# A change to a kernel

A Trainium2 kernel in raw Bass for eight cores. Each change is traced through the code before it is run; then its result is given, and at the end why.

## The inputs

From the reference program:

~~~python
D_MODEL = 2048
BATCH = 4
SEQ = 2048
DEPTH = 1
D_MIX = D_MODEL
D_RET = D_MIX // 2
D_S5 = D_MIX - D_RET
RET_HEADS = 4
RET_HEAD_DIM = D_RET // RET_HEADS
RET_CHUNK = 128
S5_GROUP = 16
S5_GROUPS = D_S5 // S5_GROUP
S5_STATE = 64
S5_DT_MIN = 0.001
S5_DT_MAX = 0.1
D_FF = -(-8 * D_MODEL // (3 * 256)) * 256
N_PROJ = 4 * D_RET + D_S5
ROPE_BASE = 10000.0
EPS = 1e-6
def setup_inputs(seed: int = 0) -> dict:
    key = jax.random.key(seed)
    ks = jax.random.split(key, 24)
    f32 = jnp.float32
    def nrm(k, shape, scale):
        return jax.random.normal(k, shape, f32) * scale
    n_idx = jnp.arange(S5_STATE, dtype=f32)
    x = nrm(ks[0], (BATCH, SEQ, D_MODEL), 1.0)
    c = nrm(ks[1], (BATCH, D_MODEL), 1.0)
    w_ada = nrm(ks[2], (DEPTH, D_MODEL, 6 * D_MODEL), D_MODEL ** -0.5)
    b_ada = nrm(ks[3], (DEPTH, 6 * D_MODEL), 0.01)
    norm1_w = 1.0 + nrm(ks[4], (DEPTH, D_MODEL), 0.02)
    w_in = nrm(ks[5], (DEPTH, D_MODEL, N_PROJ), D_MODEL ** -0.5)
    ret_norm_w = 1.0 + nrm(ks[6], (DEPTH, D_RET), 0.02)
    s5_a_re = -0.5 + nrm(ks[7], (DEPTH, S5_GROUPS, S5_STATE), 0.01)
    s5_a_im = math.pi * n_idx + nrm(ks[8], (DEPTH, S5_GROUPS, S5_STATE), 0.01)
    s5_log_step = jax.random.uniform(ks[9], (DEPTH, S5_GROUPS), f32,
                                     math.log(S5_DT_MIN), math.log(S5_DT_MAX))
    s5_b_re = nrm(ks[10], (DEPTH, S5_GROUPS, S5_STATE, S5_GROUP), (2 * S5_GROUP) ** -0.5)
    s5_b_im = nrm(ks[11], (DEPTH, S5_GROUPS, S5_STATE, S5_GROUP), (2 * S5_GROUP) ** -0.5)
    s5_c_re = nrm(ks[12], (DEPTH, S5_GROUPS, S5_GROUP, S5_STATE), 0.5)
    s5_c_im = nrm(ks[13], (DEPTH, S5_GROUPS, S5_GROUP, S5_STATE), 0.5)
    s5_d = nrm(ks[14], (DEPTH, S5_GROUPS, S5_GROUP), 1.0)
    w_glu = nrm(ks[15], (DEPTH, D_S5, D_S5), D_S5 ** -0.5)
    b_glu = nrm(ks[16], (DEPTH, D_S5), 0.01)
    w_out = nrm(ks[17], (DEPTH, D_MIX, D_MODEL), D_MIX ** -0.5)
    norm2_w = 1.0 + nrm(ks[18], (DEPTH, D_MODEL), 0.02)
    w_gate_up = nrm(ks[19], (DEPTH, D_MODEL, 2 * D_FF), D_MODEL ** -0.5)
    w_down = nrm(ks[20], (DEPTH, D_FF, D_MODEL), D_FF ** -0.5)
    final_norm_w = 1.0 + nrm(ks[21], (D_MODEL,), 0.02)
    return {'x': x, 'c': c, 'w_ada': w_ada, 'b_ada': b_ada, 'norm1_w': norm1_w,
            'w_in': w_in, 'ret_norm_w': ret_norm_w,
            's5_a_re': s5_a_re, 's5_a_im': s5_a_im, 's5_log_step': s5_log_step,
            's5_b_re': s5_b_re, 's5_b_im': s5_b_im, 's5_c_re': s5_c_re, 's5_c_im': s5_c_im,
            's5_d': s5_d, 'w_glu': w_glu, 'b_glu': b_glu, 'w_out': w_out,
            'norm2_w': norm2_w, 'w_gate_up': w_gate_up, 'w_down': w_down,
            'final_norm_w': final_norm_w}
~~~

## The kernel

This version passes the check below. Parts that the changes do not touch are left out, as marked.

~~~python
import collections
import numpy as np
import concourse.bass as bass
import concourse.mybir as mybir
from concourse.bass_utils import run_bass_kernel_spmd
F32 = mybir.dt.float32
BF16 = mybir.dt.bfloat16
AF = mybir.ActivationFunctionType
ALU = mybir.AluOpType
AX = mybir.AxisListType
D = 2048
NT = 1024
# ... lines 13 to 19 left out
RING = [("A", a) for a in range(8)] + [
    ("U", 0), ("A", 8), ("KV", 0), ("A", 9), ("KV", 1), ("A", 10), ("U", 1), ("A", 11), ("KV", 2), ("A", 12), ("KV", 3), ("A", 13),
    ("QK", 0), ("A", 14), ("VG", 0), ("A", 15), ("GLU", 0), ("A", 16), ("QK", 1), ("A", 17), ("VG", 1), ("A", 18),
    ("QK", 2), ("A", 19), ("VG", 2), ("A", 20), ("QK", 3), ("A", 21), ("VG", 3), ("A", 22), ("A", 23),
    ("WO", 0), ("WO", 1), ("WO", 2), ("WO", 3)]
SLOT = {tile: q for q, tile in enumerate(RING)}
class Names:
    pass
def declare(nc):
# ... lines 29 to 31 left out
    d.xm = din("xm", [NT, D]); d.xp = din("xp", [NP, D])
    d.pmask = din("pmask", [128, 1]); d.cT = din("cT", [128, 16])
    d.w_ada = din("w_ada", [24, 128, 8192]); d.b_ada = din("b_ada", [1, 6 * D]); d.b_adaT = din("b_adaT", [128, 96])
    d.n1w = din("n1w", [128, 16]); d.n2w = din("n2w", [128, 16]); d.fnw = din("fnw", [1, D])
# ... lines 36 to 44 left out
    d.ident = din("ident", [128, 128]); d.tri = din("tri", [128, 128])
# ... lines 46 to 50 left out
    d.out = nc.dram_tensor("out", [NT, D], F32, kind="ExternalOutput").ap()
# ... lines 52 to 55 left out
class Map:
    def __init__(self, nc, base):
        self.nc, self.at = nc, base
    def __call__(self, name, shape, dt=F32):
        n = int(np.prod(shape[1:])) * (2 if dt == BF16 else 4)
        off = self.at
        self.at = off + -(-n // 32) * 32
        assert self.at <= 229344, (name, self.at)
        return self.nc.alloc_sbuf_tensor_at(name, list(shape), dt, offset=off)
def place(nc):
    t = Names()
    m = Map(nc, 16512)
    t.identb = m("identb", [128, 128], BF16)
    t.a2 = m("a2", [128, 16]); t.sh2 = m("sh2", [128, 16])
    t.ssq = m("ssq", [128, 16]); t.rstd = m("rstd", [128, 16])
# ... lines 71 to 79 left out
    t.cT = m("cT_sb", [128, 16]); t.condb = m("condb", [128, 16], BF16)
# ... lines 81 to 83 left out
    t.crep = m("crep", [128, 16, 128], BF16)
    zone = m.at
    t.hp = m("hp", [128, 16, NP], BF16); t.hm = m("hm", [128, 16, NT], BF16)
    ring = m.at
    t.ring = [m(f"ring{i}", [128, 8192], BF16) for i in range(3)]
# ... lines 89 to 94 left out
    m = Map(nc, x)
    t.xs = [m(f"xs{i}", [128, D]) for i in range(2)]; t.xn = [m(f"xn{i}", [128, D], BF16) for i in range(2)]
    t.junk = m("junk", [128, D], BF16)
    assert m.at <= y
    m = Map(nc, y)
    t.Are, t.Aim, t.dtt, t.ar, t.ph, t.cre, t.cim, t.tA, t.tB, t.tC, t.tD = [m("s5_" + n, [128, 32]) for n in "Are Aim dtt ar ph cre cim tA tB tC tD".split()]
    t.E = m("s5_E", [128, 17, 32])
    vb = m.at
    t.eA, t.eF, t.mag, t.PWre, t.PWim = [m("s5_" + n, [128, 17, 32]) for n in "eA eF mag PWre PWim".split()]
    t.Bre, t.Bim, t.Cre, t.Cim, t.Crn, t.bbre, t.bbim, t.tE = [m("s5_" + n, [128, 32, 16]) for n in "Bre Bim Cre Cim Crn bbre bbim tE".split()]
    t.pb = [m(f"pb{i}", [128, 4, 9, 16]) for i in range(2)]
    t.Bst = [m(f"Bst{r}", [128, 4, 8, 16], BF16) for r in range(2)]
    t.CLb = [[m(f"CLb{r}{i}", [128, 4, 9, 16], BF16) for r in range(2)] for i in range(2)]
    t.w1o = [m(f"w1o{i}", [128, 1024], BF16) for i in range(2)]; t.ko = [m(f"ko{i}", [16, 8, 128], BF16) for i in range(2)]
    t.Dd = m("Dd", [16, 1024], BF16)
    t.xs.append(m("xs2", [128, D]))
    m = Map(nc, vb)
    t.vb = [m(f"vb{i}", [128, 4, 8, 16]) for i in range(2)]
    m = Map(nc, y)
    t.ssmg = m("ssmg", [128, 8, NT], BF16); t.stateb = m("stateb", [128, 4, 512], BF16)
    heads = m.at
    t.iota = m("iota_sb", [128, 256])
    t.cosp = [m(f"cosp{i}", [128, 128]) for i in range(2)]; t.sinp = [m(f"sinp{i}", [128, 128]) for i in range(2)]
    t.cosC = [m(f"cosC{i}", [128, 256]) for i in range(3)]; t.sinC = [m(f"sinC{i}", [128, 256]) for i in range(3)]
    t.frac = m("frac", [128, 256]); t.fabs = m("fabs", [128, 256]); t.prod = m("prod", [128, 256]); t.turn = m("turn", [128, 256])
    t.m1 = m("m1", [128, 2, 256]); t.m2 = m("m2", [128, 2, 256]); t.w = m("w_s5", [128, 2, 256]); t.r = m("r_s5", [128, 2, 256])
    t.m3 = m("m3", [128, 2, 128]); t.m4 = m("m4", [128, 2, 128])
# ... lines 122 to 126 left out
    m = Map(nc, y)
    t.mixT = m("mixT", [128, 8, NT], BF16)
    m = Map(nc, heads)
    t.g1bc = m("g1bc", [128, D]); t.g2bc = m("g2bc", [128, D])
# ... lines 131 to 134 left out
    m = Map(nc, x)
# ... lines 136 to 139 left out
    m = Map(nc, zone)
# ... lines 141 to 145 left out
    m = Map(nc, zone)
    t.xres = m("xres", [128, 8, D])
    place_ffn(nc, t, fixb, ring, x, y, heads)
    t.b = [nc.alloc_psum_tensor(f"bank{i}", [128, 512], F32) for i in range(8)]
    return t
def place_ffn(nc, t, fixb, ring, x, y, heads):
    wo = [ring + 16384 * (SLOT["WO", i] % 3) for i in range(3)]
    tail = Map(nc, heads + 16384)
    t.h2T = [tail(f"h2T{i}", [128, NT], BF16) for i in range(12)]
    crep = Map(nc, t.crep_at)
    t.h2T += [crep(f"h2T{i}", [128, NT], BF16) for i in range(12, 14)]
    m = Map(nc, wo[1])
# ... lines 158 to 160 left out
    m = Map(nc, wo[0])
    t.wgu += [m(f"wgu{i}", [128, 2, 16, 128], BF16) for i in range(1, 3)]
    m = Map(nc, wo[2])
    t.act = [m(f"act{i}", [128, NT], BF16) for i in range(8)]
    m = Map(nc, heads)
    t.act += [m(f"act{i}", [128, NT], BF16) for i in range(8, 12)]
    m = Map(nc, x + 16384)
    t.dw = [m(f"dw{i}", [128, 512]) for i in range(2)]
    t.xn2 = [m(f"xn2_{i}", [128, D], BF16) for i in range(2)]
    assert m.at <= y
    m = Map(nc, x + 18432)
    t.sgb = [m(f"sgb{i}", [128, 512], BF16) for i in range(2)]
    t.act += [m(f"act{i}", [128, NT], BF16) for i in range(12, 16)]
    m = Map(nc, y + 18432)
    t.act.append(m("act16", [128, NT], BF16))
    assert m.at <= heads
    m = Map(nc, fixb)
    t.act.append(m("act17", [128, NT], BF16))
    assert m.at <= t.crep_at
    wd = [Map(nc, x), Map(nc, y)]
    t.wd = [m(f"wd{i}", [128, 18, 512], BF16) for i, m in enumerate(wd)]
    wl = [Map(nc, x), Map(nc, y)]
    t.wl = [wl[i % 2](f"wl{i}", [128, 8, 512], BF16) for i in range(4)]
    m = Map(nc, heads + 16384)
    t.fnw = m("fnw_sb", [128, D]); t.ob = [m(f"ob{i}", [128, D]) for i in range(2)]
    m = Map(nc, y + 16384)
    t.junk2 = m("junk2", [128, D], BF16)
    m = Map(nc, t.crep_at)
# ... lines 189 to 195 stand in the diff
    "pe_qk rot rot_out pe_vg vg pe_sc scv sca pe_out gst gmv gsr grs yn rtok pe_rt mix "
    "pe_glu sgl ms "
    "pe_wo wm xo n2_sq n2_sr n2_rs n2_xn n2_tr n2_h n2_hv mod2 "
    "pe_gu sl act dmul pe_dn xd fsq fsr frs fob"
).split()
class Sems(collections.namedtuple("Sems", SEM_NAMES)):
    pass
def semaphores(nc):
# ... lines 204 to 206 left out
    s.d_ring = slots("d_ring", 3); s.d_xs = slots("d_xs", 3); s.d_st = slots("d_st", 2); s.d_mat = slots("d_mat", 2)
# ... lines 208 to 219 left out
def consumed(s, q):
    kind, i = RING[q]
    if kind == "A":
        return s.pe_ada, i + 1
    if kind == "U":
# ... lines 225 to 234 left out
def landed(e, s, kind, i):
    q = SLOT[kind, i]
    e.wait_ge(s.d_ring[q % 3], 16 * (q // 3 + 1))
    return q % 3
def run(kind, first, n):
    return [(kind, first + i) for i in range(n)]
PROJ = (run("U", 0, 16) + run("A", 8, 1) + run("KV", 0, 8) + run("A", 9, 1) + run("KV", 8, 8) + run("A", 10, 1)
        + run("U", 16, 16) + run("A", 11, 1) + run("KV", 16, 8) + run("A", 12, 1) + run("KV", 24, 8) + run("A", 13, 1)
        + run("QK", 0, 8) + run("A", 14, 1) + run("VG", 0, 8) + run("A", 15, 1) + run("GLU", 0, 16) + run("A", 16, 1)
        + run("QK", 8, 8) + run("A", 17, 1) + run("VG", 8, 8) + run("A", 18, 1) + run("QK", 16, 8) + run("A", 19, 1)
        + run("VG", 16, 8) + run("A", 20, 1) + run("QK", 24, 8) + run("A", 21, 1) + run("VG", 24, 8) + run("A", 22, 2)
# ... lines 246 to 248 left out
def proj_free(e, s, r):
# ... lines 250 to 252 left out
    if kind == "U":
        e.wait_ge(s.u, i + 1)
    elif kind == "KV":
        e.wait_ge(s.vp, i + 1)
        e.wait_ge(s.krot, 2 * i + 2)
    elif kind == "QK":
        e.wait_ge(s.rot, 2 * i + 2)
    elif kind == "VG":
        e.wait_ge(s.vg, 2 * i + 2)
    elif kind == "GLU":
        e.wait_ge(s.sgl, i + 1)
    elif kind == "A":
        e.wait_ge(s.ada, i + 1)
    else:
        e.wait_ge(s.wm, i + 1)
# ... lines 268 to 274 stand in the diff
            return half, r - base
    return None, None
PIECES = [(b, 128 * b, min(512, 1024 - 128 * b)) for b in range(8)] + [(b, 128 * b + 512, 512 - 128 * b) for b in range(4)]
POFF = [sum(1024 - 128 * x for x in range(b)) for b in range(8)]
def ffn_tile(i):
    part = 0
    while i >= 4 * PARTS[part] + 32:
        i -= 4 * PARTS[part] + 32
# ... lines 283 to 286 left out
def down_tile(part, q):
    return (q // 4, q % 4) if part == 2 else (q % 8, q // 8)
def strided(x):
    return x.rearrange("(c i) f -> i c f", i=8)
def sp_program(nc, d, t, s):
    e = nc.sync
    e.dma_start(out=t.cT[:], in_=d.cT[:]).then_inc(s.d_c, 16)
    def tokens(i):
        if i >= 3:
            e.wait_ge(s.n1_xn, i - 2)
        src = d.xp if i < 8 else d.xm
        e.dma_start(out=t.xs[i % 3][:], in_=src[(i % 8) * 128:(i % 8 + 1) * 128, :]).then_inc(s.d_xs[i % 3], 16)
    tokens(0)
    for x, y in ((t.n1w, d.n1w), (t.n2w, d.n2w), (t.badaT, d.b_adaT)):
        e.dma_start(out=x[:], in_=y[:]).then_inc(s.d_cond, 16)
    tokens(1); tokens(2)
# ... lines 303 to 311 stand in the diff
        i = cc % 2
        e.wait_ge(s.clb, 2 * cc + 2)
        for r in range(2):
            e.dma_start(out=d.cls[cc, :, r, :].rearrange("p (a b) -> p a b", a=4), in_=t.CLb[i][r][:, :, 0:8, :].rearrange("p a e c -> p a (e c)")).then_inc(s.d_st[i], 16)
# ... lines 316 to 325 stand in the diff
        if cc >= 2:
            e.wait_ge(s.pe_y, 4 * (cc - 1))
        else:
            e.wait_ge(s.tz, 2)
        e.dma_start(out=t.w1[i][:], in_=d.w1s[cc].rearrange("p (a r n) -> p a r n", a=4, r=2)).then_inc(s.d_mat[i], 16)
        e.dma_start(out=t.cl[i][:], in_=d.cls[cc].rearrange("p r (a b) -> p r a b", a=4)).then_inc(s.d_mat[i], 16)
        for k in range(8):
            e.dma_start(out=t.T[i][16 * k:16 * k + 16, :, 0:(k + 1) * 16], in_=d.ks[cc, :, :, (7 - k) * 16:128]).then_inc(s.d_mat[i], 16)
# ... lines 334 to 356 left out
    for x, seg, sem in ((t.g1bc, 2, s.d_g1), (t.g2bc, 5, s.d_g2)):
        e.dma_start(out=x[:], in_=d.b_ada[0:1, seg * D:(seg + 1) * D].partition_broadcast(128)).then_inc(sem, 16)
# ... lines 359 to 361 left out
    for tt in (0, 1, 2, 4, 5, 6, 7, 3):
# ... lines 363 to 368 left out
        e.dma_start(out=t.xres[:, tt, :], in_=strided(d.xm)[tt]).then_inc(s.d_xres[tt], 16)
# ... lines 370 to 376 left out
def pool_program(nc, d, t, s):
    e = nc.gpsimd
    src = {"A": d.w_ada, "U": d.w_u, "KV": d.w_kv, "QK": d.w_qk, "VG": d.w_vg, "WO": d.w_out}
    def load(q):
        if q >= 3:
            sem, n = consumed(s, q - 3)
            e.wait_ge(sem, n)
        kind, i = RING[q]
        if kind == "A":
            seg, cg = ADA[i]
            w = d.w_ada[seg * 4 + cg]
# ... lines 388 to 398 stand in the diff
    e.wait_ge(s.p_dve, P_PW)
    pb = Chain(e, s.pbk)
    def c_powers(cc):
        k = slice(4 * cc, 4 * cc + 4)
        def C(x):
            return x[:, k, :].unsqueeze(2).to_broadcast([128, 4, 9, 16])
        def W(x):
            return x[:, 8:17, k].rearrange("p e k -> p k e").unsqueeze(3).to_broadcast([128, 4, 9, 16])
        x, y = t.pb
        if cc >= 2:
            e.wait_ge(s.pe_prep, 3 * (cc - 2) + 3)
            e.wait_ge(s.d_st[cc % 2], 64 * (cc // 2))
        if cc:
            e.wait_ge(s.clb, 2 * cc)
        pb(e.tensor_tensor(x[:], C(t.Cre), W(t.PWre), op=ALU.mult))
        pb(e.tensor_tensor(y[:], C(t.Cim), W(t.PWim), op=ALU.mult)); pb.sync()
        e.tensor_tensor(t.CLb[cc % 2][0][:], x[:], y[:], op=ALU.subtract).then_inc(s.clb, 1)
        e.wait_ge(s.clb, 2 * cc + 1)
# ... lines 417 to 435 stand in the diff
            e.wait_ge(s.pe_st, n - 2)
        e.tensor_tensor(t.kp[n % 3][:, 0, :], t.ra[:, 0, :], t.rb[:, 1, :], op=ALU.subtract).then_inc(s.kp, 1)
        e.tensor_tensor(t.kp[n % 3][:, 1, :], t.ra[:, 1, :], t.rb[:, 0, :], op=ALU.add).then_inc(s.kp, 1)
    def previous_states(k):
        e.wait_ge(s.m34, 2 * k + 2)
        if k >= 2:
            e.wait_ge(s.pe_y, k - 1)
        e.tensor_tensor(t.sp[k % 2][:, 0, :], t.m3[:, 0, :], t.m4[:, 1, :], op=ALU.subtract).then_inc(s.sprev, 1)
# ... lines 444 to 457 left out
        half, n = s5_slot(r)
# ... lines 459 to 464 left out
        half, n = s5_slot(r)
# ... lines 466 to 475 left out
    for r in range(MAIN):
# ... lines 477 to 481 left out
        if kind == "U" and i % 16 == 15 or kind == "KV" and i % 8 == 7:
            load(q); load(q + 1)
# ... lines 484 to 510 left out
    for i in range(3):
        load(q); load(q + 1)
        q += 2
    for h in range(1, 4):
# ... lines 515 to 517 left out
        load(q); load(q + 1); load(q + 2); load(q + 3)
        q += 4
    gate(3)
    while q < len(RING):
        load(q)
# ... lines 523 to 552 left out
def pe_program(nc, d, t, s):
# ... lines 554 to 556 left out
    def ada(r, a):
        bank = r % 3 if a >= 8 else a % 2
        if a >= 8:
            proj_free(e, s, r)
        elif a >= 2:
            e.wait_ge(s.ada, a - 1)
        w = t.ring[landed(e, s, "A", a)]
        for kc in range(16):
            ins = e.matmul(t.b[bank][:], t.crep[:, kc, :], w[:, kc * 512:(kc + 1) * 512], start=(kc == 0), stop=(kc == 15))
        ins.then_inc(s.pe_ada, 1)
    def normed(i):
        e.wait_ge(s.n1_xn, i + 1)
# ... lines 569 to 575 stand in the diff
    def s5_matrices(cc):
        def free(q):
            if q >= 2:
                e.wait_ge(s.prep, q - 1)
        e.wait_ge(s.bst, 2 * cc + 2)
        q = 3 * cc
        free(q)
        for pair in range(4):
            for r in range(2):
                k = pair * 2 + r
                ins = e.transpose(bank_bf(t, 6 + q % 2)[:, k * 128:(k + 1) * 128], t.Bst[r][:, pair].rearrange("p a b -> p (a b)"), t.identb[:])
        ins.then_inc(s.pe_prep, 1)
        e.wait_ge(s.clb, 2 * cc + 2)
        e.wait_ge(s.d_Dd, 16)
        for half in range(2):
            q = 3 * cc + 1 + half
            free(q)
            rows = slice(64 * half, 64 * half + 64)
            for pair in range(4):
                g = 8 * cc + 2 * pair + half
                for r in range(2):
                    ins = e.matmul(t.b[6 + q % 2][0:16, pair * 128:(pair + 1) * 128], t.Bst[r][rows, pair, 0, :],
                                   t.CLb[cc % 2][r][rows, pair, 1:9, :].rearrange("p a b -> p (a b)"), start=(r == 0), stop=(r == 1))
                    if r == 0:
                        e.matmul(t.b[6 + q % 2][0:16, pair * 128 + 112:(pair + 1) * 128], t.identb[0:16, 0:16], t.Dd[:, g * 16:(g + 1) * 16], start=False, stop=False)
# ... lines 601 to 611 stand in the diff
        w = t.ring[landed(e, s, "U", cg)] if j == 0 and blk == 0 else t.ring[SLOT["U", cg] % 3]
        x = t.hm if blk else t.hp
        proj_free(e, s, r)
        if r < 2:
            e.wait_ge(s.ada, 7 + r)
        for kc in range(16):
            if r == 0:
                e.wait_ge(s.modp, kc + 1)
            elif r == 8:
                e.wait_ge(s.modm, kc + 1)
            ins = e.matmul(t.b[r % 3][:], x[:, kc, j::8] if blk else x[:, kc, j * 128:(j + 1) * 128], w[:, kc * 512:(kc + 1) * 512], start=(kc == 0), stop=(kc == 15))
        ins.then_inc(s.pe_u, 1)
    def kv_tile(r, n):
        h, tt = divmod(n, 8)
        w = t.ring[landed(e, s, "KV", h) if tt == 0 else SLOT["KV", h] % 3]
        proj_free(e, s, r)
        for kc in range(16):
            ins = e.matmul(t.b[r % 3][:], t.hp[:, kc, tt * 128:(tt + 1) * 128], w[:, kc * 512:(kc + 1) * 512], start=(kc == 0), stop=(kc == 15))
# ... lines 630 to 635 left out
        if n == 0:
            e.wait_ge(s.prep, 24)
        for dc in range(2):
            ins = e.matmul(t.b[7][:, dc * 256:(dc + 1) * 256], t.kp[n % 3][:, dc, :], t.vp[n % 3][:], start=(n % 8 == 0 and dc == 0), stop=(n % 8 == 7), skip_group_check=True)
        ins.then_inc(s.pe_st, 1)
    def u_blocks(k):
        if k % 16 == 0:
            e.wait_ge(s.u, 16 * (k // 16 + 1))
# ... lines 644 to 650 stand in the diff
                ins = e.transpose(bank_bf(t, 4)[:, (2 * g + blk) * 128:(2 * g + blk + 1) * 128], t.utok[:, blk, l + g, :], t.identb[:])
        ins.then_inc(s.pe_trp, 1)
    def s_block(k):
        cc = k // 4
        if k % 4 == 0:
            e.wait_ge(s.d_mat[cc % 2], 160 * (cc // 2 + 1))
        e.wait_ge(s.ub, k + 1)
        if k:
# ... lines 659 to 663 left out
    def outputs(k):
        cc = k // 4
# ... lines 666 to 668 left out
        elif k % 4 == 0:
# ... lines 670 to 677 left out
    def to_features(cc, half):
# ... lines 679 to 682 left out
        for i in range(4 * half, 4 * half + 4):
            ins = e.transpose(bank_bf(t, 4)[:, (4 + i % 4) * 128:(5 + i % 4) * 128], t.gy[:, 7 - i, :, :].rearrange("p g c -> p (g c)"), t.identb[:])
        ins.then_inc(s.pe_ft, 1)
    def s5_before(r):
        half, n = s5_slot(r)
# ... lines 688 to 692 left out
        if 0 <= n < 16:
            if n == 0 and half:
                e.wait_ge(s.ft, 8)
            elif n >= 8 and n % 4 < 2:
# ... lines 697 to 699 left out
        half, n = s5_slot(r)
# ... lines 701 to 707 left out
    for r in range(MAIN):
        kind, i = PROJ[r]
        s5_before(r)
        if kind == "U":
            u_tile(r, i)
            if i in (16, 17):
                kv_state(i - 2)
        elif kind == "KV":
            kv_tile(r, i)
            if i % 16 >= 2:
                kv_state(i - 2)
# ... lines 719 to 724 stand in the diff
        h, p = divmod(j, 8)
        w = t.ring[landed(e, s, "QK", h) if p == 0 else SLOT["QK", h] % 3]
        g, half = (p % 4) // 2, p % 2
        col = (p // 4) * 256 + half * 128
        proj_free(e, s, r)
        for kc in range(16):
            ins = e.matmul(t.b[r % 3][:], w[:, kc * 512 + col:kc * 512 + col + 128], t.hm[:, kc, g * 512:(g + 1) * 512], start=(kc == 0), stop=(kc == 15))
        ins.then_inc(s.pe_qk, 1)
    def vg_tile(r, j):
        h, tt = divmod(j, 8)
        w = t.ring[landed(e, s, "VG", h) if tt == 0 else SLOT["VG", h] % 3]
        proj_free(e, s, r)
        for kc in range(16):
            ins = e.matmul(t.b[r % 3][:], t.hm[:, kc, tt * 128:(tt + 1) * 128], w[:, kc * 512:(kc + 1) * 512], start=(kc == 0), stop=(kc == 15))
# ... lines 739 to 758 left out
    def retention(h):
        e.wait_ge(s.vg, 16 * h + 16)
        e.wait_ge(s.st, h + 1)
        for a in range(8):
# ... lines 763 to 766 left out
            elif i >= 4 and i % 2 == 0:
# ... lines 768 to 778 left out
    def ret_transpose(h, half):
# ... lines 780 to 782 left out
        for dc in range(2):
            for i in range(4):
                ins = e.transpose(bank_bf(t, 3)[:, (dc * 4 + i) * 128:(dc * 4 + i + 1) * 128], t.rtok[4 * half + i][:, dc * 128:(dc + 1) * 128], t.identb[:])
        ins.then_inc(s.pe_rt, 1)
        done.rt += 1
    def glu(r0):
        w = t.ring[landed(e, s, "GLU", 0)]
# ... lines 790 to 797 left out
    for h in range(4):
# ... lines 799 to 807 left out
        ada(r, (14, 17, 19, 21)[h])
# ... lines 809 to 816 left out
        ada(r, (15, 18, 20, 22)[h])
        r += 1
        if h == 3:
            ada(r, 23)
            r += 1
        scores(h)
        if h == 0:
            glu(r)
            r += 16
            ada(r, 16)
            r += 1
    def wo_part(w, kcs):
        p, tt, cg = w // 16, (w % 16) // 2, w % 2 + 2 * (w // 16)
        wt = t.ring[landed(e, s, "WO", cg) if tt == 0 else SLOT["WO", cg] % 3]
        for kc in kcs:
            src = t.mixT[:, kc, tt::8] if kc < 8 else t.mixS[:, kc - 8, tt * 128:(tt + 1) * 128]
            ins = e.matmul(t.b[(r + w) % 3][:], src, wt[:, kc * 512:(kc + 1) * 512], start=(kc == 8), stop=(kc == 7))
        return ins
    def norm2_transpose(tt):
        e.wait_ge(s.n2_xn, tt + 1)
        for half in range(2):
# ... lines 838 to 840 left out
            for f in range(8):
                ins = e.transpose(bank_bf(t, 4 + j % 4)[:, f * 128:(f + 1) * 128], t.xn2[tt % 2][:, (half * 8 + f) * 128:(half * 8 + f + 1) * 128], t.identb[:])
# ... lines 843 to 860 left out
    def ffn_free(i):
# ... lines 862 to 867 left out
        elif j % 2:
# ... lines 869 to 899 left out
                ins = e.matmul(t.b[i % 8][:], t.act[fi][:, tt * 128:(tt + 1) * 128], w[:, fi, :], start=(fi == 0), stop=(fi == n - 1))
            ins.then_inc(s.pe_dn, 1)
            i += 1
def act_program(nc, d, t, s):
    e = nc.scalar
    e.wait_ge(s.d_c, 16)
    e.activation(t.condb[:], t.cT[:], AF.Silu).then_inc(s.condb, 1)
    def square(i):
        e.wait_ge(s.d_xs[i % 3], 16 * (i // 3 + 1))
        if i:
            e.wait_ge(s.n1_sq, i)
        e.activation(t.junk[:], t.xs[i % 3][:], AF.Square, accum_out=t.ssq[:, i:i + 1]).then_inc(s.n1_sq, 1)
        e.wait_ge(s.n1_sq, i + 1)
        if i == 0:
# ... lines 914 to 920 stand in the diff
            e.copy(h[:, half * 8:half * 8 + 8, c:c + 128], bank_bf(t, XB[j % 3]).rearrange("p (a b) -> p a b", a=8)).then_inc(s.n1_h, 1)
    def s5_matrices(cc):
        i = cc % 2
        if cc >= 2:
            e.wait_ge(s.d_st[i], 64 * (cc // 2))
        for k in range(3):
            q = 3 * cc + k
            e.wait_ge(s.pe_prep, q + 1)
            if k == 0:
                e.copy(t.w1o[i][:], bank_bf(t, 6 + q % 2)).then_inc(s.prep, 1)
            else:
                e.copy(t.ko[i][:, k - 1::2, :], t.b[6 + q % 2][0:16, :].rearrange("p (a b) -> p a b", a=4)).then_inc(s.prep, 1)
    square(0); square(1); square(2)
    e.wait_ge(s.d_lam, 64)
    e.activation(t.dtt[:], t.dtt[:], AF.Exp).then_inc(s.p_act, 1)
# ... lines 936 to 942 stand in the diff
    e.activation(t.mag[:], t.eA[:], AF.Exp).then_inc(s.p_act, 1)
    token_tiles(1)
    e.wait_ge(s.p_dve, P_F)
    e.activation(t.PWim[:], t.eF[:], AF.Sin, scale=TWO_PI).then_inc(s.p_act, 1)
# ... lines 947 to 956 stand in the diff
            e.wait_ge(s.m34, 2 * k - 4)
        e.wait_ge(s.fr2, k + 1)
        e.activation(t.sinC[i][:], t.frac[:], AF.Sin, scale=-TWO_PI).then_inc(s.tab, 1)
        e.activation(t.fabs[:], t.frac[:], AF.Abs).then_inc(s.tab1, 1)
        e.wait_ge(s.tab1, k + 1)
        e.activation(t.cosC[i][:], t.fabs[:], AF.Sin, scale=-TWO_PI, bias=t.halfpi[:, 0:1]).then_inc(s.tab, 1)
    def turns(k):
        if k == 0:
            e.wait_ge(s.d_iota, 16)
        else:
            e.wait_ge(s.fr2, k)
        e.activation(t.prod[:], t.iota[:], AF.Copy, scale=t.ph8[:, k:k + 1]).then_inc(s.prod, 1)
    def u_tile(r, i):
        cg, j = divmod(i, 16)
# ... lines 971 to 977 stand in the diff
        dst = t.utok[:, blk, :, 16 * (7 - j):16 * (8 - j)]
        src = t.b[r % 3][:].rearrange("p (a b) -> p a b", b=16)
        if blk:
            e.copy(dst, src).then_inc(s.u, 1)
        else:
            e.activation(dst, src, AF.Copy, scale=t.pmask[:, 0:1]).then_inc(s.u, 1)
    def prefix_value(r, n):
# ... lines 985 to 994 left out
    def u_blocks(k):
# ... lines 996 to 998 left out
        e.copy(t.ub[k % 4][:], bank_bf(t, 4)[:, 0:512].rearrange("p (a b) -> p a b", a=2)).then_inc(s.ub, 1)
# ... lines 1000 to 1005 left out
    def to_features(cc, half):
        e.wait_ge(s.pe_ft, 2 * cc + half + 1)
        e.copy(t.ssmg[:, cc, half * 512:half * 512 + 512], bank_bf(t, 4)[:, 512:1024]).then_inc(s.ft, 1)
    def s5_last(r):
        half, n = s5_slot(r)
# ... lines 1011 to 1013 left out
        if n == -1:
            turns(k + 1)
        if -1 <= n < 15:
            tables(k + 1)
        if -1 <= n < 14:
            turns(k + 2)
    def s5_first(r):
        half, n = s5_slot(r)
        if half is None:
            return
        if 0 <= n < 16:
            u_blocks(16 * half + n)
        if n >= 7 and n % 4 in (3, 0):
            to_features(4 * half + (n - 7) // 4, (n + 1) % 4)
        if n >= 6 and n % 4 == 2:
            gelu(4 * half + n // 4 - 1)
    for r in range(MAIN):
        kind, i = PROJ[r]
# ... lines 1032 to 1037 stand in the diff
            if i in (10, 26):
                state(i // 8 - 1)
            prefix_value(r, i)
        if r in LATE:
            s5_matrices(LATE[r])
        s5_last(r)
    def vg_tile(r, j):
        h, tt = divmod(j, 8)
# ... lines 1046 to 1062 left out
    def mixed(h, half):
# ... lines 1064 to 1067 left out
        for dc in range(2):
            e.activation(t.mixT[:, 2 * h + dc, half * 512:half * 512 + 512], bank_bf(t, 3)[:, dc * 512:dc * 512 + 512], AF.Copy, scale=t.rnw[:, 2 * h + dc:2 * h + dc + 1]).then_inc(s.mix, 1)
# ... lines 1070 to 1099 left out
    def square2(tt):
# ... lines 1101 to 1103 left out
        e.activation(t.junk2[:], t.xres[:, tt, :], AF.Square, accum_out=t.ssq2[:, tt:tt + 1]).then_inc(s.n2_sq, 1)
        e.wait_ge(s.n2_sq, tt + 1)
        e.activation(t.rstd2[:, tt:tt + 1], t.ssq2[:, tt:tt + 1], AF.Sqrt, scale=1.0 / D, bias=t.eps[:, 0:1]).then_inc(s.n2_sr, 1)
    def normed2(tt):
# ... lines 1108 to 1110 left out
        for f in range(8):
            e.activation(t.h2T[f][:, tt * 128:(tt + 1) * 128], bank_bf(t, 4 + 2 * tt % 4)[:, f * 128:(f + 1) * 128], AF.Identity,
# ... lines 1113 to 1125 left out
    for tt in range(8):
# ... lines 1127 to 1130 left out
        e.activation(t.junkf[:], t.xres[:, tt, :], AF.Square, accum_out=q).then_inc(s.fsq, 1)
        e.wait_ge(s.fsq, tt + 1)
        e.activation(t.rstdf[:, tt:tt + 1], q, AF.Sqrt, scale=1.0 / D, bias=t.eps[:, 0:1]).then_inc(s.fsr, 1)
P_EA, P_F, P_PW = 6, 12, 14
def dve_program(nc, d, t, s):
    e = nc.vector
    p = Chain(e, s.p_dve)
    vc = Chain(e, s.vchain)
    p(e.memset(t.halfpi[:], TWO_PI / 4))
    p(e.memset(t.eps[:], EPS))
    e.wait_ge(s.condb, 1)
    e.tensor_copy(t.crep[:], t.condb[:].unsqueeze(2).to_broadcast([128, 16, 128])).then_inc(s.crep, 1)
# ... lines 1143 to 1146 left out
    def magnitudes():
        e.wait_ge(s.d_lam, 64)
        e.wait_ge(s.p_act, 1)
        v(e.tensor_tensor(t.ar[:], t.Are[:], t.dtt[:], op=ALU.mult))
        v(e.tensor_tensor(t.tA[:], t.Aim[:], t.dtt[:], op=ALU.mult))
        v(e.tensor_scalar(t.ph[:], t.tA[:], 1.0 / TWO_PI, None, op0=ALU.mult))
        v(e.tensor_tensor(t.eA[:], t.E[:], b17(t.ar), op=ALU.mult))
        assert p.n == P_EA
    def turns():
        v(e.tensor_scalar(t.tB[:], t.ph[:], 8.0, None, op0=ALU.mult))
        v(e.tensor_scalar(t.tC[:], t.tB[:], ROUND, -ROUND, op0=ALU.add, op1=ALU.add))
        v(e.tensor_tensor(t.ph8[:], t.tB[:], t.tC[:], op=ALU.subtract))
        v(e.tensor_tensor(t.eF[:], t.E[:], b17(t.ph), op=ALU.mult))
        e.wait_ge(s.p_act, 2)
        v(e.tensor_scalar(t.eA[:], t.eF[:], ROUND, -ROUND, op0=ALU.add, op1=ALU.add))
        v(e.tensor_tensor(t.eF[:], t.eF[:], t.eA[:], op=ALU.subtract))
        assert p.n == P_F
    def input_matrices():
        e.wait_ge(s.p_act, 5)
        e.wait_ge(s.d_s5, 64)
        v(e.tensor_tensor(t.PWre[:], t.PWre[:], t.mag[:], op=ALU.mult))
        v(e.tensor_tensor(t.PWim[:], t.PWim[:], t.mag[:], op=ALU.mult))
        assert p.n == P_PW
        v(e.tensor_copy(t.rho[:], t.mag[:, 8, :]))
        lre, lim = t.PWre[:, 1, :], t.PWim[:, 1, :]
        v(e.tensor_scalar(t.tA[:], lre, -1.0, None, op0=ALU.add))
        v(e.tensor_tensor(t.tB[:], t.Are[:], t.Are[:], op=ALU.mult))
        v(e.tensor_tensor(t.tC[:], t.Aim[:], t.Aim[:], op=ALU.mult))
        v(e.tensor_tensor(t.tB[:], t.tB[:], t.tC[:], op=ALU.add))
        v(e.reciprocal(t.tD[:], t.tB[:]))
        v(e.tensor_tensor(t.cre[:], t.tA[:], t.Are[:], op=ALU.mult))
        v(e.tensor_tensor(t.tC[:], lim, t.Aim[:], op=ALU.mult))
        v(e.tensor_tensor(t.cre[:], t.cre[:], t.tC[:], op=ALU.add))
        v(e.tensor_tensor(t.cre[:], t.cre[:], t.tD[:], op=ALU.mult))
        v(e.tensor_tensor(t.cim[:], lim, t.Are[:], op=ALU.mult))
        v(e.tensor_tensor(t.tC[:], t.tA[:], t.Aim[:], op=ALU.mult))
        v(e.tensor_tensor(t.cim[:], t.cim[:], t.tC[:], op=ALU.subtract))
        v(e.tensor_tensor(t.cim[:], t.cim[:], t.tD[:], op=ALU.mult))
        def bc(x):
            return x[:].unsqueeze(2).to_broadcast([128, 32, 16])
        v(e.tensor_tensor(t.bbre[:], t.Bre[:], bc(t.cre), op=ALU.mult))
        v(e.tensor_tensor(t.tE[:], t.Bim[:], bc(t.cim), op=ALU.mult))
        v(e.tensor_tensor(t.bbre[:], t.bbre[:], t.tE[:], op=ALU.subtract))
        v(e.tensor_tensor(t.bbim[:], t.Bim[:], bc(t.cre), op=ALU.mult))
        v(e.tensor_tensor(t.tE[:], t.Bre[:], bc(t.cim), op=ALU.mult))
        v(e.tensor_tensor(t.bbim[:], t.bbim[:], t.tE[:], op=ALU.add))
        e.wait_ge(s.d_small, 96)
        e.tensor_scalar(t.vdecm[:], t.vdecay[:], t.pmask[:, 0:1], None, op0=ALU.mult).then_inc(s.vdec, 1)
    def b_powers(cc):
        k = slice(4 * cc, 4 * cc + 4)
        def B(x):
            return x[:, k, :].unsqueeze(2).to_broadcast([128, 4, 8, 16])
        def W(x):
            return x[:, 0:8, k].rearrange("p e k -> p k e").unsqueeze(3).to_broadcast([128, 4, 8, 16])
        x, y = t.vb
        if cc:
            e.wait_ge(s.pe_prep, 3 * cc)
            e.wait_ge(s.bst, 2 * cc)
        for r, (pa, pb, op) in enumerate(((t.PWre, t.PWim, ALU.subtract), (t.PWim, t.PWre, ALU.add))):
            vb(e.tensor_tensor(x[:], B(t.bbre), W(pa), op=ALU.mult))
            vb(e.tensor_tensor(y[:], B(t.bbim), W(pb), op=ALU.mult)); vb.sync()
            e.tensor_tensor(t.Bst[r][:], x[:], y[:], op=op).then_inc(s.bst, 1)
            e.wait_ge(s.bst, 2 * cc + r + 1)
    vb = Chain(e, s.vbk)
    def ada(a):
        seg, cg = ADA[a]
        bank = t.b[PLACE["A", a] % 3 if a >= 8 else a % 2]
        c = slice(cg * 512, (cg + 1) * 512)
        f = slice(4 * cg, 4 * cg + 4)
        e.wait_ge(s.pe_ada, a + 1)
        if seg in (2, 5):
            g = t.g1bc if seg == 2 else t.g2bc
            e.wait_ge(s.d_g1 if seg == 2 else s.d_g2, 16)
            e.tensor_tensor(g[:, c], bank[:], g[:, c], op=ALU.add).then_inc(s.ada, 1)
            return
        vc.sync()
        if a > 8:
            e.wait_ge(s.mod2, a - 8)
        for i in range(4):
            ins = e.scalar_tensor_tensor(t.diag[:, i, :], bank[:, i * 128:(i + 1) * 128], 1.0, t.identb[:], op0=ALU.mult, op1=ALU.mult, accum_out=t.ared[:, i:i + 1])
        ins.then_inc(s.ada, 1)
        e.wait_ge(s.ada, a + 1)
        b = t.badaT[:, seg * 16 + 4 * cg:seg * 16 + 4 * cg + 4]
        if seg in (0, 3):
            out = t.sh1 if seg == 0 else t.sh2
            ins = e.tensor_tensor(out[:, f], t.ared[:], b, op=ALU.add)
        else:
            out, w = (t.a1, t.n1w) if seg == 1 else (t.a2, t.n2w)
            vc(e.scalar_tensor_tensor(t.ared2[:], t.ared[:], 1.0, b, op0=ALU.add, op1=ALU.add)); vc.sync()
            ins = e.tensor_tensor(out[:, f], t.ared2[:], w[:, f], op=ALU.mult)
        if seg in (0, 1):
            vc(ins); vc.sync()
        else:
            ins.then_inc(s.mod2, 1)
    def normed(i):
        q = t.rstd[:, i:i + 1]
        e.wait_ge(s.n1_sr, i + 1)
        e.reciprocal(q, q).then_inc(s.n1_rs, 1)
        e.wait_ge(s.n1_rs, i + 1)
        if i >= 2:
            e.wait_ge(s.n1_tr, 2 * i - 2)
        e.tensor_scalar(t.xn[i % 2][:], t.xs[i % 3][:], q, None, op0=ALU.mult).then_inc(s.n1_xn, 1)
# ... lines 1249 to 1277 stand in the diff
        e.wait_ge(s.turn, k + 1)
        e.wait_ge(s.prod, k + 1)
        e.scalar_tensor_tensor(t.frac[:], t.turn[:], ROUND, t.prod[:], op0=ALU.subtract, op1=ALU.subtract).then_inc(s.fr2, 1)
    def two(x, c=slice(0, 256)):
        return x[:, c].unsqueeze(1).to_broadcast([128, 2, c.stop - c.start])
    def rotate(k):
        S = t.b[5][:].rearrange("p (a b) -> p a b", a=2)
        e.wait_ge(s.pe_S, k + 1)
# ... lines 1286 to 1314 left out
        half, n = s5_slot(r)
# ... lines 1316 to 1322 left out
        half, n = s5_slot(r)
# ... lines 1324 to 1329 left out
    for r in range(MAIN):
# ... lines 1331 to 1334 left out
        elif kind == "A":
            ada(i)
        s5_last(r)
    def qk_tile(r, j):
        h, q = divmod(j, 8)
        g, half = (q % 4) // 2, q % 2
# ... lines 1341 to 1345 left out
        elif q == 4 and h == 0:
# ... lines 1347 to 1383 left out
    for h in range(4):
# ... lines 1385 to 1391 left out
        ada((14, 17, 19, 21)[h])
        ada((15, 18, 20, 22)[h])
        if h == 3:
            ada(23)
        scores(h)
        if h == 0:
# ... lines 1398 to 1401 left out
            ada(16)
# ... lines 1403 to 1417 left out
    def normed2(tt):
        e.wait_ge(s.n2_tr, 2 * tt + 2)
        for f in range(8, 16):
            e.tensor_scalar(t.h2T[f][:, tt * 128:(tt + 1) * 128], bank_bf(t, 5 + 2 * tt % 4)[:, (f - 8) * 128:(f - 7) * 128],
# ... lines 1422 to 1488 left out
def make_in_maps(inp):
# ... lines 1490 to 1519 left out
    def beside(a, b):
        return weights(np.concatenate([a.reshape(D, 4, 1, 256), b.reshape(D, 4, 1, 256)], axis=2).reshape(D, 2048), 512)
# ... lines 1522 to 1525 left out
    common = dict(
# ... lines 1527 to 1535 left out
        ident=np.eye(128, dtype=f32), tri=np.triu(np.ones((128, 128), f32)),
# ... lines 1537 to 1541 left out
    for r in range(8):
        b, half = r // 2, r % 2
        m = dict(common)
        here = slice(half * 1024, half * 1024 + 1024)
        m["xm"] = np.ascontiguousarray(x[b, here])
# ... lines 1547 to 1561 left out
        b, half = r // 2, r % 2
        out[b, half * 1024:(half + 1) * 1024] = res.results[r]["out"]
    return out
~~~

## The check

Each version is built for the chip and then run in the instruction-level simulator with its race detector on. The run must end, and the outputs must be finite and agree with the reference within bounds. A version can fail by a data race, a semaphore race, a deadlock, NaN or inf, wrong values, a read of memory that it has not written, or a refusal by the build. The simulator fills memory that was never written with NaN and refuses most reads of bytes that still belong to an earlier tile.

## Change 1, to the kernel above

~~~diff
--- before.py
+++ after.py
@@ -189,7 +189,7 @@
     t.junkf = m("junkf", [128, D], BF16)
 SEM_NAMES = (
     "d_c d_cond d_small d_identb d_lam d_s5 d_Dd d_iota d_fnw d_kq d_g1 d_g2 "
-    "condb crep pe_ada ada vchain p_dve p_act n1_sq n1_sr n1_rs n1_xn n1_tr n1_h modp modm "
+    "condb crep pe_ada ada vchain p_dve p_act n1_sq n1_sr n1_rs n1_xn n1_tr n1_h n1_hv modp modm "
     "cneg vbk bst pbk clb pe_prep prep tz "
     "pe_u u prod turn fr2 tab1 tab ub pe_trp pe_S m12 w scan m34 sprev gelu pe_y pe_ft ft "
     "pe_kv krot kp vp vdec pe_st st "
@@ -268,7 +268,14 @@
 def bank_bf(t, i):
     return t.b[i][:].bitcast(BF16)
 XB = (3, 4, 5)
-LATE = {3: 3, 5: 4, 8: 5, 10: 6, 12: 7}
+LATE = {2: 6, 5: 7}
+def normed_out(e, s, j):
+    if j < 16:
+        e.wait_ge(s.n1_h, j + 1)
+    elif j % 2:
+        e.wait_ge(s.n1_hv, (j - 16) // 2 + 1)
+    else:
+        e.wait_ge(s.n1_h, 16 + (j - 16) // 2 + 1)
 def s5_slot(r):
     for half, base in ((0, PLACE["KV", 0]), (1, PLACE["KV", 16])):
         if base - 1 <= r < base + 21:
@@ -303,9 +310,11 @@
     for x, y in ((t.Are, d.A_re), (t.Aim, d.A_im), (t.dtt, d.LS)):
         e.dma_start(out=x[:], in_=y[:]).then_inc(s.d_lam, 16)
     e.dma_start(out=t.E[:], in_=d.E.rearrange("p (a b) -> p a b", b=32)).then_inc(s.d_lam, 16)
-    tokens(3)
+    for i in range(3, 6):
+        tokens(i)
     for x, y in ((t.Bre, d.B_re), (t.Bim, d.B_im), (t.Cre, d.C_re), (t.Cim, d.C_im)):
         e.dma_start(out=x[:], in_=y.rearrange("p (a b) -> p a b", b=16)).then_inc(s.d_s5, 16)
+    tokens(6); tokens(7)
     for x, y in ((t.pmask, d.pmask), (t.tri, d.tri), (t.rnw, d.rnw), (t.bglu, d.bglu), (t.kscale, d.kscale), (t.vdecay, d.vdecay)):
         e.dma_start(out=x[:], in_=y[:]).then_inc(s.d_small, 16)
     def store(cc):
@@ -316,10 +325,12 @@
         e.wait_ge(s.prep, 3 * cc + 3)
         e.dma_start(out=d.w1s[cc], in_=t.w1o[i][:]).then_inc(s.d_st[i], 16)
         e.dma_start(out=d.ks[cc], in_=t.ko[i][:]).then_inc(s.d_st[i], 16)
-    for i in range(4, 16):
+    for cc in range(6):
+        store(cc)
+    landed(e, s, "U", 0)
+    for i in range(8, 16):
         tokens(i)
-    for cc in range(8):
-        store(cc)
+    store(6); store(7)
     def mats(cc):
         i = cc % 2
         e.wait_ge(s.d_st[i], 64 * (cc // 2 + 1))
@@ -388,11 +399,17 @@
         else:
             w = d.w_glu if kind == "GLU" else src[kind][i]
         e.dma_start(out=t.ring[q % 3][:], in_=w).then_inc(s.d_ring[q % 3], 16)
+    def tokens_landed(i):
+        e.wait_ge(s.d_xs[i % 3], 16 * (i // 3 + 1))
+    e.dma_start(out=t.identb[:], in_=d.ident[:]).then_inc(s.d_identb, 16)
     load(0)
-    e.dma_start(out=t.identb[:], in_=d.ident[:]).then_inc(s.d_identb, 16)
-    load(1); load(2)
+    tokens_landed(2)
+    load(1)
+    tokens_landed(5)
+    load(2)
     e.dma_start(out=t.Dd[:], in_=d.Ddiag[:]).then_inc(s.d_Dd, 16)
-    load(3); load(4)
+    tokens_landed(7)
+    load(3)
     e.wait_ge(s.d_s5, 64)
     e.tensor_scalar(t.Crn[:], t.Cre[:], -1.0, None, op0=ALU.mult).then_inc(s.cneg, 1)
     e.wait_ge(s.cneg, 1)
@@ -417,19 +434,20 @@
         pb(e.tensor_tensor(x[:], C(t.Crn), W(t.PWim), op=ALU.mult))
         pb(e.tensor_tensor(y[:], C(t.Cim), W(t.PWre), op=ALU.mult)); pb.sync()
         e.tensor_tensor(t.CLb[cc % 2][1][:], x[:], y[:], op=ALU.subtract).then_inc(s.clb, 1)
-    for cc in range(2):
-        load(5 + cc)
+    for cc in range(5):
         c_powers(cc)
-    load(7); load(8); load(9)
-    c_powers(2)
+        load(4 + cc)
+    c_powers(5); c_powers(6)
+    tokens_landed(13)
+    load(9)
+    c_powers(7)
+    tokens_landed(15)
     load(10)
     e.wait_ge(s.n1_xn, 16)
     e.wait_ge(s.n1_sq, 16)
     e.wait_ge(s.n1_tr, 32)
     for i in range(2):
         e.memset(t.T[i][:], 0.0).then_inc(s.tz, 1)
-    for cc in range(3, 8):
-        c_powers(cc)
     def prefix_key(n):
         e.wait_ge(s.krot, 2 * n + 2)
         if n >= 3:
@@ -569,7 +587,7 @@
         for half in range(2):
             j = 2 * i + half
             if j >= 3:
-                e.wait_ge(s.n1_h, j - 2)
+                normed_out(e, s, j - 3)
             for f in range(8):
                 ins = e.transpose(bank_bf(t, XB[j % 3])[:, f * 128:(f + 1) * 128], t.xn[i % 2][:, (half * 8 + f) * 128:(half * 8 + f + 1) * 128], t.identb[:])
             ins.then_inc(s.n1_tr, 1)
@@ -601,11 +619,14 @@
             ins.then_inc(s.pe_prep, 1)
     e.wait_ge(s.crep, 1)
     e.wait_ge(s.d_identb, 16)
-    for a in range(8):
+    for a, tiles, blocks in ((0, (0,), ()), (1, (1, 2, 3), ()), (2, (4, 5), ()), (3, (6, 7), ()), (4, (), ()),
+                             (5, (), (0,)), (6, (), (1, 2)), (7, (), (3, 4))):
+        for i in tiles:
+            normed(i)
+        for cc in blocks:
+            s5_matrices(cc)
         ada(None, a)
-        normed(2 * a); normed(2 * a + 1)
-        if a >= 5:
-            s5_matrices(a - 5)
+    s5_matrices(5)
     def u_tile(r, i):
         cg, j = divmod(i, 16)
         blk, j = divmod(j, 8)
@@ -644,7 +665,7 @@
         if k:
             e.wait_ge(s.ub, k)
         if k == 0:
-            e.wait_ge(s.n1_h, 32)
+            normed_out(e, s, 30); normed_out(e, s, 31)
         l = 2 * (k % 16)
         for g in range(2):
             for blk in range(2):
@@ -719,6 +740,8 @@
         else:
             ada(r, i)
         s5_after(r)
+        if r < 8:
+            normed(8 + r)
         if r in LATE:
             s5_matrices(LATE[r])
     def qk_tile(r, j):
@@ -914,7 +937,7 @@
             e.wait_ge(s.p_dve, 2)
         e.activation(t.rstd[:, i:i + 1], t.ssq[:, i:i + 1], AF.Sqrt, scale=1.0 / D, bias=t.eps[:, 0:1]).then_inc(s.n1_sr, 1)
     def normed(i):
-        for half in range(2):
+        for half in range(2 if i < 8 else 1):
             j = 2 * i + half
             h, c = (t.hp, i * 128) if i < 8 else (t.hm, (i - 8) * 128)
             e.wait_ge(s.n1_tr, j + 1)
@@ -936,7 +959,7 @@
     def token_tiles(a):
         for i in (2 * a, 2 * a + 1):
             normed(i)
-            if i + 3 < 16:
+            if i + 3 < 8:
                 square(i + 3)
     token_tiles(0)
     e.wait_ge(s.p_dve, P_EA)
@@ -947,10 +970,10 @@
     e.activation(t.eA[:], t.eF[:], AF.Abs).then_inc(s.p_act, 1)
     e.wait_ge(s.p_act, 4)
     e.activation(t.PWre[:], t.eA[:], AF.Sin, scale=-TWO_PI, bias=t.halfpi[:, 0:1]).then_inc(s.p_act, 1)
-    for a in range(2, 8):
-        token_tiles(a)
-        if a >= 5:
-            s5_matrices(a - 5)
+    token_tiles(2); token_tiles(3)
+    for cc in range(6):
+        s5_matrices(cc)
+    square(8)
     def tables(k):
         i = k % 3
         if k >= 3:
@@ -971,7 +994,6 @@
         blk, j = divmod(j, 8)
         e.wait_ge(s.pe_u, i + 1)
         if i == 0:
-            e.wait_ge(s.n1_tr, 32)
             e.wait_ge(s.d_small, 96)
         if i == 16:
             e.wait_ge(s.pe_trp, 16)
@@ -1032,6 +1054,10 @@
         s5_first(r)
         if kind == "U":
             u_tile(r, i)
+            if r < 8:
+                if r < 7:
+                    square(9 + r)
+                normed(8 + r)
             if i == 17:
                 state(1)
         elif kind == "KV":
@@ -1249,29 +1275,49 @@
     def modulate(h, fc, sem):
         e.tensor_scalar(h[:, fc, :], h[:, fc, :], t.a1[:, fc:fc + 1], t.sh1[:, fc:fc + 1], op0=ALU.mult, op1=ALU.add).then_inc(sem, 1)
     e.wait_ge(s.d_identb, 16)
-    for a in range(8):
-        normed(2 * a); normed(2 * a + 1)
-        if a == 0:
-            e.wait_ge(s.d_cond, 48)
-        ada(a)
-        if a == 0:
-            magnitudes()
-        elif a == 1:
-            turns()
-        elif a == 2:
-            input_matrices()
-        elif a in (4, 5, 7):
-            if a == 4:
-                e.wait_ge(s.n1_h, 16)
-            for fc in {4: range(8), 5: range(8, 12), 7: range(12, 16)}[a]:
-                modulate(t.hp, fc, s.modp)
-        if a in (3, 5, 6):
-            b_powers((3, 5, 6).index(a))
-    e.wait_ge(s.n1_h, 32)
+    def second_half(i):
+        c = (i - 8) * 128
+        e.wait_ge(s.n1_tr, 2 * i + 2)
+        e.tensor_copy(t.hm[:, 8:16, c:c + 128], bank_bf(t, XB[(2 * i + 1) % 3]).rearrange("p (a b) -> p a b", a=8)).then_inc(s.n1_hv, 1)
+    normed(0)
+    e.wait_ge(s.d_cond, 48)
+    ada(0)
+    normed(1); normed(2)
+    magnitudes()
+    normed(3)
+    ada(1)
+    turns()
+    normed(4); normed(5)
+    ada(2)
+    input_matrices()
+    normed(6); normed(7)
+    b_powers(0)
+    ada(3)
+    e.wait_ge(s.n1_h, 16)
+    for fc in range(8):
+        modulate(t.hp, fc, s.modp)
+    b_powers(1)
+    ada(4)
+    b_powers(2)
+    ada(5)
+    for fc in range(8, 12):
+        modulate(t.hp, fc, s.modp)
+    b_powers(3)
+    ada(6)
+    b_powers(4); b_powers(5)
+    ada(7)
+    for fc in range(12, 16):
+        modulate(t.hp, fc, s.modp)
+    for i in range(8, 16):
+        normed(i)
+        if i > 8:
+            second_half(i - 1)
+        if i in (8, 11):
+            b_powers(6 if i == 8 else 7)
+    second_half(15)
+    normed_out(e, s, 30)
     for fc in range(16):
         modulate(t.hm, fc, s.modm)
-    for cc in range(3, 8):
-        b_powers(cc)
     def phases(k):
         if k:
             e.wait_ge(s.tab, 2 * k)
~~~

### Trace

1. The diff in order.
- `SEM_NAMES`: adds `n1_hv`.
- `LATE` becomes `{2: 6, 5: 7}`. `normed_out(j)` maps a transpose group j to `n1_h` or `n1_hv`.
- SP: tokens 3..7 come early, then stores 0..5, `landed(U, 0)`, tokens 8..15 and stores 6, 7.
- Pool: `identb` loads first, ring loads are paced by `d_xs`, and `c_powers` is interleaved with the loads.
- PE: `normed(0..7)` and `s5_matrices(0..4)` are spread among `ada(0..7)`, and `s5_matrices(5)` follows `ada(7)`. `normed(8 + r)` follows tile r for r < 8. Banks 3, 4, 5 are used by transposes, 6, 7 by s5, 0..2 by tiles.
- ACT: `normed` copies only half 0 for i >= 8. Squares 9..15 and `normed(8..15)` move into the U loop. `u_tile` loses `e.wait_ge(s.n1_tr, 32)`.
- DVE: `second_half(i)` copies PSUM to `hm[:, 8:16]`. The order of `ada`, `b_powers` and `modulate` changes.

2. New semaphore counts. ACT increments `n1_h` 2·8 + 8 = 24 times and DVE increments `n1_hv` 8 times. `normed_out(30)` waits `n1_h` ≥ 16 + 7 + 1 = 24; `normed_out(31)` waits `n1_hv` ≥ 15//2 + 1 = 8. For j = 19 PE asks for j = 16: `n1_h` ≥ 17, which is ACT's copy of tile 8. Each semaphore has one incrementing engine. Closed by the two formulas.

3. Banks `XB[j % 3]`. Group 16 is in bank 4 (ACT), 17 in bank 5 (DVE), 18 in bank 3 (ACT). Three consecutive groups have three banks, and PE waits for the reader of j - 3 before reuse. The Trainium skill's PSUM page says two engines on one bank and quadrant collide; these are different banks. VectorE may read PSUM and write bf16 to SBUF. Closed.

4. Can the early part deadlock?
- DVE `normed(2)` needs `n1_tr` 2, from PE `normed(0)`, which precedes `ada(0)`. DVE `normed(3)` needs 4, from PE tile 1, before `ada(1)`. Both arrive.
- Pool `c_powers(2)` needs `pe_prep` 3. PE runs `s5_matrices(0)` before `ada(5)`, whose weights were loaded by `load(5)` after `c_powers(1)`. PE `s5_matrices(2)` needs `clb` 6, from `c_powers(2)`. `c_powers(4)` needs `pe_prep` 9, before `ada(6)`. `load(8)` (U 0) needs `pe_ada` 6. All are met.
- DVE `b_powers(5)` needs `pe_prep` 15, which PE reaches before `ada(7)`.

5. The U loop, r = 0..7.
- SP leaves `landed(U, 0)` after `load(8)`; `tokens(8)` needs `n1_xn` 6.
- PE tile 0 needs `modp` 16, which DVE finishes before `normed(8)`.
- PE `normed(8)` follows tile 0, so `n1_tr` reaches 18, and DVE `normed(10)` proceeds.
- `b_powers(7)` needs `pe_prep` 21, from `s5_matrices(6)` at r = 2. That needs `bst` 14 and `clb` 14, from `b_powers(6)` (after DVE `normed(8)`) and `c_powers(6)`.
- `c_powers(7)` waits for tokens 13, hence `n1_xn` 11, from DVE `normed(10)`, before `b_powers(7)`. `s5_matrices(7)` at r = 5 can follow.
No cycle appears.

6. The removed ACT wait. `u_tile(0)` writes `t.utok[:, 0, :, 112:128]`. Formerly ACT had passed `n1_tr` 32 by then, so every token tile had left `xs` and `xn`. Now tile 0 is evacuated while tokens 8..15 are still moving. Does `utok` share bytes with `xs` or `xn`? Its allocation is among the left-out lines, so its possible places have to be bounded from printed sizes.

7. Size of `utok`. `src` is rearranged to [128, 32, 16], the last dim spans 8·16 = 128, and `blk` has two values. The identity `identb` and `bank_bf` transpose outputs make it BF16. So it holds 2·32·128·2 = 16384 bytes per partition.

8. Minimum space without `utok`.
- Before `zone`: 16512 + 256 (`identb`) + 4·64 + 4096 (`crep`) = 21120.
- `hp` and `hm`: 65536 (`hp` takes eight 128-column tiles). Ring: 49152. Ring ends no lower than 135808.
- x region: 16384 + 8192 + 4096 = 28672, so y ≥ 164480.
- y map: 1408 + 2176 + 10880 + 16384 + 4608 + 2048 + 4608 + 4096 + 4096 + 2048 + 8192 = 60544, ending no lower than 225024.
The limit is 229344, so at most 4320 bytes are free. A private 16384-byte `utok` cannot fit among the constants, after the ring, or between x and y.

9. Could it sit in the y map? The passing code writes `utok` from r = 0 while `LATE` still runs s5 blocks 3..7 up to r = 12, reading `Bst`, `CLb`, `w1o`, `ko`, `Dd`. These lie at y + 35456 .. y + 52352. Starting after them, `utok` would end at y + 68736 ≥ 233216, above 229344. Below them, `PWre`, `PWim`, `Cre`, `Cim`, `Crn`, `bbre`, `bbim` and `pb` stay live for late `b_powers` and `c_powers`. The gaps, such as `Bre` and `Bim` with 4096 bytes, are too small. The ring, `hp` and `hm` are live too. What remains is the x region, for which a later `Map(nc, x)` exists. This rests on the passing version being race free, which the text states.

10. Overlap inside x. `xs0`, `xs1` occupy 0..16384 and `xn0`, `xn1` 16384..24576. With at most 4320 bytes of slack, `utok` starts somewhere in 0..16608. Its `blk` 0 half is 8192 bytes long, and tile 0 writes 32 bytes out of each 256 of it. For every start that half meets `xs0`, `xs1` or `xn`:
- start 0: `xs0`, which receives tokens 9.
- start 12288: the upper half of `xs1` (tokens 10) and `xn0`, which DVE `normed(8)` writes.
- start 16384 or just above: `xn0`, possibly the first bytes of `xn1`.

11. Is that ordered? ACT `u_tile(0)` now waits only for `pe_u` 1 and `d_small` 96, then writes. `square(9)`, which waits for tokens 9, comes afterwards on ACT. SP issues `tokens(9)` and `tokens(10)` after `n1_xn` 7 and 8, long reached. DVE runs `normed(8)` right after its modulations, with nothing tying it to `u` 1. PE reads `xn0` in `normed(8)` after tile 0, also without waiting for `u`. So ACT's write is unordered with the token DMA or with the `xn` write and read, whichever placement holds. Pool's memsets of `T` keep their waits on `n1_xn` 16, `n1_sq` 16 and `n1_tr` 32.

12. Weighing. The semaphore counts, banks and dependency chains traced in steps 2 to 5 close. The removed `n1_tr` wait leaves `utok` written over token buffers still in use, in the first projection tile. The race detector should report it before corrupted values could reach an output. The exact alias is inferred from byte totals, as the allocation line is left out. The forecast is a data race between ACT's first `utok` copy and the second-half token tiles.

Verdict before the run: it fails with a data race (chance of passing: 9 in 100).

### Result

The version failed with a data race.

~~~text
RaceCondition: Single-core race (core 0)
WRITE(utok_79) without proper synchronization with prior op WRITE(xs0_86) that updates d_xs0 to 64, but this WRITE only waited on d_xs0 >= 48. The prior op is SDMA packets on HWDGE queue of SP (qSPDynamicHW) engines 0,1,2,3,4,5,6,7,8,9,10,11,12,13,14,15 (#51 on engine 0).
Prior Instruction I-331 :  SP DMACopy out=[dt.float32@xs0_86_set:[[2048, 128], [1, 2048]]] in=[dt.float32@xm_set+262144:[[2048, 128], [1, 2048]]] queue=qSPDynamicHW mode=Copy oob_is_err=True cce_op=AluOpType.bypass single_packet=False ant_dge_precooked=True  update:S[d_xs0]+=16
Current Instruction I-11692 : ACT Activation out=[dt.bfloat16@utok_79_set+112:[[8192, 128], [128, 32], [1, 16]]] in=[dt.float32@bank0_set:[[512, 128], [1, 512]], 0, dt.float32@pmask_sb_54_set:[[1, 128], [1, 1]], 0] func=ActivationFunctionType.Copy  update:S[u]++1
~~~

## Trying a fix

Step 11 found it: ACT's `utok` write, having waited only for `d_xs0` 48, is unordered with `tokens(9)` into `xs0`, count 64. Restoring `n1_tr` 32 alone deadlocks PE at tile 3, so all token tiles must finish within tiles 0 to 2, with `b_powers(7)` after them.

~~~diff
--- before.py
+++ after.py
@@ -741,6 +741,6 @@
             ada(r, i)
         s5_after(r)
-        if r < 8:
-            normed(8 + r)
+        for n in range(8 + 3 * r, min(11 + 3 * r, 16)):
+            normed(n)
         if r in LATE:
             s5_matrices(LATE[r])
@@ -995,4 +995,5 @@
         e.wait_ge(s.pe_u, i + 1)
         if i == 0:
+            e.wait_ge(s.n1_tr, 32)
             e.wait_ge(s.d_small, 96)
         if i == 16:
@@ -1054,9 +1055,10 @@
         s5_first(r)
         if kind == "U":
+            if r == 0:
+                for n in range(8, 16):
+                    if n < 15:
+                        square(n + 1)
+                    normed(n)
             u_tile(r, i)
-            if r < 8:
-                if r < 7:
-                    square(9 + r)
-                normed(8 + r)
             if i == 17:
                 state(1)
@@ -1313,7 +1315,8 @@
         if i > 8:
             second_half(i - 1)
-        if i in (8, 11):
-            b_powers(6 if i == 8 else 7)
+        if i == 8:
+            b_powers(6)
     second_half(15)
+    b_powers(7)
     normed_out(e, s, 30)
     for fc in range(16):
~~~

`n1_tr` 32 follows every token load, `xs` read and `xn` read, so no `utok` write can meet them. PE reaches 32 before tile 3 first needs `u` 1. `b_powers(7)` now waits for `pe_prep` 21 only after the token work, which breaks the cycle through ACT's late `s5_matrices(6)`. The risks are the left-out `proj_free` lines, likely without a wait for the first three tiles, and a second race in the reordered s5 stores. The chain closes on the printed lines. Chance of passing: 80 in 100.

The patched version passed the check.

The run confirms that the restored `n1_tr` 32 and the new order end without a race or deadlock; it was not run on a chip. It cures the fault. It gives up part of the change's overlap: all second-half transposes now fall within tiles 0 to 2, and tile 0's copy waits for them. "must finish" holds only while the buffers stay where they are. The try puts the deadlock of the wait alone at the wrong place. ACT would be held in `u_tile(0)`, before `square(9)`, so DVE could not finish `normed(9)`, and PE would stop in its own `normed(9)` after tile 1, before it reached tile 3. The chain also does not close on printed lines alone: that `proj_free` holds PE at tile 3 and not before is inferred, since its first lines are left out. The deadlock of the wait alone and the move of `b_powers(7)` were not run separately.

## Why change 1 failed

The rule, from the message: an engine's write must be ordered after a DMA's prior write of the same bytes. In the earlier passing kernel, ACT's `normed(15)`, ahead of the U loop, had already waited for `n1_tr` 32 and so supplied that order; the `e.wait_ge(s.n1_tr, 32)` before its first `utok` write repeated it. A chip would be harmed (not run): in ACT's program order the copy precedes `square(9)`, so a token landing first is damaged before its square reads it, and one landing later overwrites `utok`.

The trace in hindsight. The forecast was right. Step 11 decided it. Step 10 has one false sub-case: at start 16384 it says "`xn0`, possibly the first bytes of `xn1`". Each `xn` is 2048·2 = 4096 bytes, so the 8192-byte half from 16384 to 24576 covers all of both. The verdict does not depend on it. Steps 8 to 10 inferred the alias from byte totals because the allocation is left out; step 9 also leaned on the earlier pass. The message settles the sharing with `xs0` and confirms step 7's 8192 elements. The exact start stays unprinted; the patched version needs no knowledge of it, since `n1_tr` 32 guards `xs` and `xn` alike.

To carry over. When a change removes a wait before the first write of a buffer, or moves work on older buffers past that write, check which older buffers share its bytes and whether their last writes, DMAs included, and their last reads are still ordered before it.
